# A change to a kernel

A Trainium2 kernel in Tile for eight cores. Each change is traced through the code before it is run; then its result is given, and at the end why.

## The inputs

From the reference program:

~~~python
D_MODEL = 2048
BATCH = 1
SEQ = 256
DEPTH = 1
D_CONV = 512
N_CONV_GROUPS = 4
D_ATT = 1024
N_HEADS = 8
HEAD_DIM = 128
D_CFM = 512
N_CFM_GROUPS = 4
D_MIX = D_CONV + D_ATT + D_CFM
D_IN = 3 * D_CONV + 3 * D_ATT + 2 * D_CFM
SHORT_CONV_W = 3
CFM_CONV_W = 31
MOBA_BLOCK = 256
MOBA_TOPK = 3
Q_CHUNK = 64
N_GROUPS = 4
EXPERTS_PER_GROUP = 8
N_EXPERTS = N_GROUPS * EXPERTS_PER_GROUP
TOPK_IN_GROUP = 2
D_EXPERT = 512
ROW_BLOCK = 128
EPS = 1e-6
NEG = -1e30
kernel_name = 'hymba_parallel_conv_moba_conformer_hmoe'
_drawn_inputs = setup_float32
def setup_float32(seed: int = 0) -> dict:
    key = jax.random.key(0)
    ks = jax.random.split(key, 20)
    L, D = DEPTH, D_MODEL
    def nrm(k, shape, scale):
        return jax.random.normal(k, shape, jnp.float32) * scale
    return {
        'x': nrm(ks[0], (BATCH, SEQ, D), 1.0),
        'norm1_g': 1.0 + nrm(ks[1], (L, D), 0.01),
        'w_in': nrm(ks[2], (L, D, D_IN), D ** -0.5),
        'conv_a_w': nrm(ks[3], (L, SHORT_CONV_W, D_CONV), SHORT_CONV_W ** -0.5),
        'conv_c_w': nrm(ks[4], (L, CFM_CONV_W, D_CFM), CFM_CONV_W ** -0.5),
        'conv_c_b': nrm(ks[5], (L, D_CFM), 0.01),
        'ln_c_g': 1.0 + nrm(ks[6], (L, D_CFM), 0.01),
        'ln_c_b': nrm(ks[7], (L, D_CFM), 0.01),
        'w_out': nrm(ks[8], (L, D_MIX, D), D_MIX ** -0.5),
        'norm2_g': 1.0 + nrm(ks[9], (L, D), 0.01),
        'router_g_w': nrm(ks[10], (L, D, N_GROUPS), D ** -0.5),
        'router_g_b': nrm(ks[11], (L, N_GROUPS), 0.01),
        'router_e_w': nrm(ks[12], (L, D, N_EXPERTS), D ** -0.5),
        'router_e_b': nrm(ks[13], (L, N_EXPERTS), 0.01),
        'w_gate': nrm(ks[14], (L, N_EXPERTS, D, D_EXPERT), D ** -0.5),
        'w_up': nrm(ks[15], (L, N_EXPERTS, D, D_EXPERT), D ** -0.5),
        'w_down': nrm(ks[16], (L, N_EXPERTS, D_EXPERT, D), D_EXPERT ** -0.5),
        'final_g': 1.0 + nrm(ks[17], (D,), 0.01),
    }
def setup_float32(seed=0):
    import zlib
    import numpy as np
    out = dict(_drawn_inputs(seed))
    spreads = {}
    factors = {'norm1_g': 2.909,
     'conv_c_b': 3.441,
     'ln_c_g': 14.004,
     'ln_c_b': 49.054,
     'norm2_g': 3.218,
     'router_g_b': 8.883,
     'router_e_b': 19.693,
     'final_g': 180.779}
    for name, (base, spread) in spreads.items():
        noise = np.random.default_rng([zlib.crc32(name.encode()), seed]).standard_normal(out[name].shape)
        drawn = base * np.exp(spread * noise) if base else spread * noise
        out[name] = __import__('jax').numpy.asarray(drawn.astype(out[name].dtype))
    for name, factor in factors.items():
        out[name] = (out[name] * factor).astype(out[name].dtype)
    return out
def setup_inputs():
    return {k: jnp.asarray(v).astype(jnp.bfloat16) for k, v in setup_float32(0).items()}
~~~

## The kernel

This version passes the check below. Parts that the changes do not touch are left out, as marked.

~~~python
import ml_dtypes
import numpy as np
import concourse.bass as bass
from concourse import mybir
BF = mybir.dt.bfloat16
F16 = mybir.dt.float16
F32 = mybir.dt.float32
ALU = mybir.AluOpType
ACTF = mybir.ActivationFunctionType
AX = mybir.AxisListType
AXES = ("core_a", "core_b", "hbm")
EPS = 1e-6
C = 64
NE = 4
def input_shard_spec():
    return {
        "conv_a_w": (None, None, AXES),
        "conv_c_w": (None, None, AXES),
        "conv_c_b": (None, AXES),
        "ln_c_g": (None, AXES),
        "ln_c_b": (None, AXES),
        "w_out": (None, None, AXES),
# ... lines 23 to 27 left out
    }
def _consts(nc):
    p = np.arange(128)
    ident = (p[:, None] == p[None, :]).astype(np.float32)
# ... lines 32 to 36 left out
    iota = np.broadcast_to(np.arange(C, dtype=np.float32), (128, C))
# ... lines 38 to 40 left out
    own = np.zeros((8, 128, 2, 32), np.float32)
# ... lines 42 to 45 left out
    own = own.reshape(8 * 128, 64).astype(ml_dtypes.bfloat16)
    slope = np.zeros((8, 128, 1), np.float32)
    for r in range(8):
        slope[r] = 2.0 ** (-(r + 1))
# ... lines 50 to 53 left out
        nc.inline_tensor(own, name="ktab_own"),
        nc.inline_tensor(slope.reshape(1024, 1), name="ktab_slope"),
    )
def kernel(tc, ins, outs):
    nc = tc.nc
    out = outs[0][0]
    tab_i, tab_b, tab_f, tab_own, tab_slope = _consts(nc)
    sy, act, dve, pool_e, pe = nc.sync, nc.scalar, nc.vector, nc.gpsimd, nc.tensor
    stream = []
    def load(out_ap, in_ap, depth=5):
        i = sy.dma_start(out=out_ap, in_=in_ap)
        if len(stream) >= depth:
            tc.add_manual_dep(
                i.ins,
                stream[-depth].ins.name,
                mybir.DependencyInfo(mybir.DependencyClass.Sync, mybir.DependencyReason.DATA),
                reason="stream depth",
            )
        stream.append(i)
# ... lines 73 to 75 left out
    ):
        st_lg = cst.tile([128, 2, 37], F32, name="lg")
        xn_all = cst.tile([128, 2, 8, 256], BF, name="xn_all")
        identb = cst.tile([128, 128], BF, name="identb")
        tabb = cst.tile([128, 128 + 64 + C], BF, name="tabb")
        tabf = cst.tile([128, 256], F32, name="tabf")
        own = cst.tile([128, 2, 32], BF, name="own")
        slope = cst.tile([128, 1], F32, name="slope")
        gT2 = cst.tile([128, 16], F32, name="gT2")
        rbias = cst.tile([128, 36], BF, name="rbias")
        tri, sel, iota = tabb[:, 0:128], tabb[:, 128:192], tabb[:, 192 : 192 + C]
        identf, grpf = tabf[:, 0:128], tabf[:, 128:256]
        gf = cst.tile([128, 512], BF, name="gf")
        onesb = cst.tile([128, 128], BF, name="onesb")
        onesf = cst.tile([128, 128], F32, name="onesf")
        act.dma_start(out=identb[:], in_=tab_i[:])
        x_sb = wp.tile([128, 2, 2048], BF, name="x_sb", tag="Xg0")
        xv = ins["x"][0].rearrange("(c p) d -> p c d", p=128)
        for q in range(4):
            load(x_sb[:, :, 512 * q : 512 * q + 512], xv[:, :, 512 * q : 512 * q + 512])
        pid_sp = sy.partition_id()
        pid_act = act.partition_id()
        pid_dve = dve.partition_id()
        pid_pool = pool_e.partition_id()
        epst = cst.tile([128, 1], F32, name="epst")
        act.preload_act_table_set("natural_log_exp_and_others")
        pool_e.memset(epst[:], EPS)
        pool_e.memset(onesb[:], 1.0)
        def rsqrt(dst, src, scale, part=slice(0, 128)):
            act.activation(dst, src, ACTF.Ln, bias=epst[part], scale=scale)
            act.activation(dst, dst, ACTF.Exp, scale=-0.5)
        pool_e.memset(onesf[:], 1.0)
        def load_expert(e, slot):
            gs = ins["w_gate"][0, e].rearrange("(p k) f -> p k f", p=128)
            us = ins["w_up"][0, e].rearrange("(p k) f -> p k f", p=128)
            ds_ = ins["w_down"][0, e].rearrange("(k p) f -> p k f", p=128)
            gt, dt_ = [], []
            for q in range(4):
                g = wp.tile([128, 4, 2, 512], BF, name="wgu", tag=f"{slot}g{q}")
                gt.append(g)
                for s in range(2):
                    k0 = 4 * q + 2 * s
                    load(g[:, 2 * s : 2 * s + 2, 0, :], gs[:, k0 : k0 + 2])
                    load(g[:, 2 * s : 2 * s + 2, 1, :], us[:, k0 : k0 + 2])
            for q in range(4):
                d = wp.tile([128, 4, 512], BF, name="wd", tag=f"{slot}d{q}")
                dt_.append(d)
                for s in range(2):
                    load(d[:, 2 * s : 2 * s + 2], ds_[:, 2 * s : 2 * s + 2, 512 * q : 512 * q + 512])
            return gt, dt_
        with tc.sbuf_pool(name="pa", bufs=1) as pa, tc.psum_pool(name="psa", bufs=8) as psp:
            def bank():
                return psp.tile([128, 512], F32, name="bk", tag="bk")
            def bankb():
                return psp.tile([128, 1024], BF, name="bkb", tag="bk")
            ln_src = pa.tile([1, 512], F32, name="ln_src")
            ln_dst = pa.tile([8, 512], F32, name="ln_dst")
            ac_src = pa.tile([128, 2, 256], BF, name="ac_src")
            ac_dst = pa.tile([128, 8, 2, 256], BF, name="ac_dst")
            yb_src = pa.tile([128, 256], F16, name="yb_src")
            yb_dst = pa.tile([128, 8, 256], F16, name="yb_dst")
            st_src = pa.tile([128, 2, 37], F32, name="st_src")
            st_dst = pa.tile([128, 8, 2, 37], F32, name="st_dst")
            xn_src = pa.tile([128, 2, 256], BF, name="xn_src")
# ... lines 140 to 146 left out
            gv = pa.tile([16, 128], BF, name="gv")
            act.dma_start(out=gv[:], in_=ins["norm1_g"][0].rearrange("(k p) -> k p", p=128))
            win = ins["w_in"][0].rearrange("(k p) c -> p k c", p=128)
            w12 = wp.tile([128, 16, 256], BF, name="w12", tag="Xg3")
            wq = wp.tile([128, 16, 128], BF, name="wq", tag="Xd0")
            wk = wp.tile([128, 16, 128], BF, name="wk", tag="Xd1")
            wv = wp.tile([128, 16, 128], BF, name="wv", tag="Xd2")
            wb = wp.tile([128, 16, 64], BF, name="wb", tag="Xd3")
            for dst, off, wid in (
                (w12[:, :, 0:64], 512, 64),
                (w12[:, :, 64:128], 4608, 64),
# ... lines 158 to 160 left out
                (wk[:], 2560, 128),
                (wv[:], 3584, 128),
                (wb[:], 0, 64),
            ):
                for h in range(2):
                    load(dst[:, 8 * h : 8 * h + 8], win[:, 8 * h : 8 * h + 8, bass.ds(pid_sp * wid + off, wid)])
            cw = pa.tile([31, 128], BF, name="cw")
            dve.memset(cw[:], 0.0)
            pool_e.dma_start(out=cw[28:31, 0:64], in_=ins["conv_a_w"][0])
            pool_e.dma_start(out=cw[:, 64:128], in_=ins["conv_c_w"][0])
            cvec = pa.tile([128, 3], BF, name="cvec")
            dve.memset(cvec[:], 0.0)
            for i, n in enumerate(("conv_c_b", "ln_c_g", "ln_c_b")):
                pool_e.dma_start(out=cvec[64:128, i : i + 1], in_=ins[n][0].rearrange("(p o) -> p o", o=1))
            act.dma_start(out=tabf[:], in_=tab_f[:])
            act.dma_start(out=tabb[:], in_=tab_b[:])
            act.dma_start(out=slope[:], in_=tab_slope[bass.ds(pid_act * 128, 128), :])
            for j in range(4):
                act.dma_start(out=gf[32 * j : 32 * j + 32], in_=ins["final_g"][512 * j : 512 * j + 512].rearrange("(o f) -> o f", o=1).to_broadcast([32, 512]))
            act.dma_start(out=own[:], in_=tab_own[bass.ds(pid_act * 128, 128), :].rearrange("p (c m) -> p c m", c=2))
            rw = pa.tile([128, 2, 36], BF, name="rw")
            pool_e.dma_start(out=rw[:, :, 0:4], in_=ins["router_g_w"][0].rearrange("(m p) e -> p m e", p=128))
            pool_e.dma_start(out=rw[:, :, 4:36], in_=ins["router_e_w"][0].rearrange("(m p) e -> p m e", p=128))
            pool_e.dma_start(out=rbias[:, 0:4], in_=ins["router_g_b"][0:1, :].to_broadcast([128, 4]))
            pool_e.dma_start(out=rbias[:, 4:36], in_=ins["router_e_b"][0:1, :].to_broadcast([128, 32]))
            g2l = pa.tile([128, 18], BF, name="g2l")
            pool_e.dma_start(
                out=g2l[:, 0:2],
                in_=ins["norm2_g"][0, bass.ds(pid_pool * 256, 256)].rearrange("(m p) -> p m", p=128),
            )
            pool_e.dma_start(out=g2l[:, 2:18], in_=ins["norm2_g"][0].rearrange("(p k) -> p k", p=128))
            gT = pa.tile([128, 16], F32, name="gT")
            cwT = pa.tile([128, 31], F32, name="cwT")
            cvf = pa.tile([128, 5], F32, name="cvf")
            R = pa.tile([128, 256], F32, name="R")
            hi = wp.tile([128, 16, 256], BF, name="hi", tag="Xg1")
            lo = wp.tile([128, 16, 256], BF, name="lo", tag="Xg2")
            scr = wp.tile([128, 2048], BF, name="scr", tag="Bd3")
            scr2 = wp.tile([128, 2048], BF, name="scr2", tag="Bd2")
            bias = pa.tile([128, 2, 256], F32, name="bias")
            g2f = pa.tile([128, 2], F32, name="g2f")
            rwg = pa.tile([128, 2, 36], F32, name="rwg")
            xl = pa.tile([128, 2, 256], BF, name="xl")
            wac = pa.tile([128, 8, 256], BF, name="wac")
            wyb = pa.tile([128, 8, 256], BF, name="wyb")
# ... lines 206 to 211 left out
            def fpa(name, w=256):
                return pa.tile([128, w], F32, name=name)
            ms = tc.manual_schedule(engines={mybir.EngineType.PE, mybir.EngineType.Activation, mybir.EngineType.DVE, mybir.EngineType.Pool})
            ms.__enter__()
            cbuf = wp.tile([128, 4, 256], F32, name="cbuf", tag="Bd1")
            zbuf = wp.tile([128, 1024], F32, name="zbuf", tag="Bd0")
            zp, dr = zbuf[:, 0:286], zbuf[:, 512:768]
            pT = pa.tile([128, 2, 256], F32, name="pT")
            pool_e.memset(zp[:, 0:30], 0.0)
            pool_e.memset(pT[:, 1, 0:128], 0.0)
            pool_e.tensor_copy(cvf[:, 0:3], cvec[:])
            pool_e.tensor_scalar(cvf[:, 3:5], cvec[:, 1:3], -1.0, None, ALU.mult)
            pool_e.iota(bias[:], [[-128, 2], [1, 256]], base=0, channel_multiplier=-1, allow_small_or_imprecise_dtypes=True)
            pool_e.tensor_scalar(bias[:], bias[:], slope[:], None, ALU.mult)
            pool_e.affine_select(
                out=bias[:], in_=bias[:], pattern=[[128, 2], [-1, 256]], compare_op=ALU.is_ge, fill=-1e30, base=0, channel_multiplier=1
            )
            pool_e.tensor_copy(g2f[:], g2l[:, 0:2])
            pool_e.tensor_copy(gT2[:], g2l[:, 2:18])
            for m in range(2):
                pool_e.tensor_scalar(rwg[:, m], rw[:, m], g2f[:, m : m + 1], None, ALU.mult)
            gps = bankb()
            pe.transpose(gps[:, 0:16], gv[:], identb[0:16, 0:16])
            dve.tensor_copy(gT[:], gps[:, 0:16])
            p1 = bank()
            def xpose(k):
                xt = bankb()
                for c in range(2):
                    pe.transpose(xt[:, c * 128 : c * 128 + 128], x_sb[:, c, 128 * k : 128 * k + 128], identb[:])
                act.activation(hi[:, k], xt[:, 0:256], ACTF.Copy, scale=gT[:, k : k + 1])
                dve.scalar_tensor_tensor(lo[:, k], xt[:, 0:256], gT[:, k : k + 1], hi[:, k], ALU.mult, ALU.subtract)
            def pstep(ps, w, k, mcols=128):
                pe.matmul(ps[0:mcols, 0:256], w[:, k], hi[:, k], start=(k == 0), stop=False)
                pe.matmul(ps[0:mcols, 0:256], w[:, k], lo[:, k], start=False, stop=(k == 15))
            LAG = 5
            for k in range(16 + LAG):
                if k < 16:
                    xpose(k)
                if k >= LAG:
                    pstep(p1, w12[:, :, 0:128], k - LAG)
            ss = pa.tile([128, 2], F32, name="ss")
            rstd = pa.tile([128, 2], F32, name="rstd")
            rstdq = pa.tile([128, 2], F32, name="rstdq")
            act.activation(scr[:], x_sb[:, 0], ACTF.Square, accum_out=ss[:, 0:1])
            dve.scalar_tensor_tensor(scr2[:], x_sb[:, 1], 1.0, x_sb[:, 1], ALU.mult, ALU.mult, accum_out=ss[:, 1:2])
            rsqrt(rstd[:], ss[:], 1.0 / 2048)
            for c in range(2):
                dve.tensor_scalar(dr[:, 128 * c : 128 * c + 128], identf, rstd[:, c : c + 1], None, ALU.mult)
            dve.tensor_scalar(rstdq[:], rstd[:], 128.0**-0.5, None, ALU.mult)
            p2 = bank()
            for k in range(12):
                pstep(p2, w12[:, :, 128:256], k)
            rps = bank()
            pe.matmul(rps[:, 0:256], onesf[:], dr, start=True, stop=True)
            act.copy(R[:], rps[:, 0:256])
            for k in range(12, 16):
                pstep(p2, w12[:, :, 128:256], k)
            cps = bankb()
            pe.transpose(cps[:, 0:31], cw[:], identb[0:31, 0:31])
            act.copy(cwT[:], cps[:, 0:31])
            t1, t2 = fpa("t1"), fpa("t2")
            dve.tensor_tensor(t1[:], p1[:, 0:256], R[:], ALU.mult)
            dve.tensor_tensor(t2[:], p2[:, 0:256], R[:], ALU.mult)
            hp = slice(64, 128)
            act.preload_act_table_set("sigmoid_and_others")
            act.activation(t2[hp], t2[hp], ACTF.Sigmoid)
            act.preload_act_table_set("natural_log_exp_and_others")
            dve.tensor_tensor(zp[:, 30:286], t1[:], t2[:], ALU.mult)
            zz = fpa("zz", 512)
            cv = zz[:, 0:256]
            cv2, cv3 = cbuf[:, 0], cbuf[:, 1]
            ND = 17
            dve.tensor_scalar(cv, zp[:, 30:286], cwT[:, 30:31], cvf[:, 0:1], ALU.mult, ALU.add)
            dve.tensor_scalar(cv2, zp[:, 29:285], cwT[:, 29:30], None, ALU.mult)
            for i, j in enumerate(range(28, 30 - ND, -1)):
                o = cv2 if i % 2 else cv
                dve.scalar_tensor_tensor(o, zp[:, j : j + 256], cwT[:, j : j + 1], o, ALU.mult, ALU.add)
            act.activation(cv3, zp[:, 0:256], ACTF.Copy, scale=cwT[:, 0:1])
            for j in range(1, 31 - ND):
                pr = cbuf[:, 2 + j % 2]
                act.activation(pr, zp[:, j : j + 256], ACTF.Copy, scale=cwT[:, j : j + 1])
                pool_e.tensor_tensor(cv3, cv3, pr, ALU.add)
            dve.tensor_tensor(cv, cv, cv2, ALU.add)
            dve.tensor_tensor(cv, cv, cv3, ALU.add)
            act.activation(zz[hp, 256:512], cv[hp], ACTF.Square)
            eB = load_expert(1, "B")
            pq = bank()
            for k in range(16):
                pstep(pq, wq, k)
            pk = bank()
            for k in range(16):
                pstep(pk, wk, k)
            qT, kT = fpa("qT"), fpa("kT")
            act.copy(qT[:], pq[:, 0:256])
            dve.tensor_tensor(kT[:], pk[:, 0:256], R[:], ALU.mult)
            lps = bank()
            pe.matmul(lps[0:1, :], onesf[hp, 0:1], zz[hp, :], start=True, stop=True)
            act.copy(ln_src[:], lps[0:1, :])
            n = cc.remote_dma_broadcast_einops(ln_dst[:], ln_src[:], remote_sem=s_ln, repeat="R p f -> S (R p) f")
            cc.wait_inc(s_ln, n, acquire=[ln_dst[:]])
            sm = pa.tile([128, 2, 256], F32, name="sm")
            mx = pa.tile([128, 2, 3], F32, name="mx")
            sc = [bank(), bank()]
            for c in range(2):
                wdt = 128 * (c + 1)
                pe.matmul(sc[c][:, 0:wdt], qT[:, 128 * c : 128 * c + 128], kT[:, 0:wdt], start=True, stop=True)
            for c in range(2):
                wdt = 128 * (c + 1)
                s = sm[:, c, 0:wdt]
                dve.scalar_tensor_tensor(s, sc[c][:, 0:wdt], rstdq[:, c : c + 1], bias[:, c, 0:wdt], ALU.mult, ALU.add)
                dve.tensor_reduce(mx[:, c, 0:1], s, AX.X, ALU.max, negate=True)
                act.activation(s, s, ACTF.Exp, bias=mx[:, c, 0:1], accum_out=mx[:, c, 1:2])
            for c in range(2):
                wdt = 128 * (c + 1)
                s = sm[:, c, 0:wdt]
                dve.reciprocal(mx[:, c, 2:3], mx[:, c, 1:2])
                dve.tensor_scalar(s, s, mx[:, c, 2:3], None, ALU.mult)
            v = pa.tile([128, 2, 128], F32, name="v")
            for c in range(2):
                pv = bank()
                for k in range(16):
                    pe.matmul(pv[:, 0:128], hi[:, k, 128 * c : 128 * c + 128], wv[:, k], start=(k == 0), stop=False)
                    pe.matmul(pv[:, 0:128], lo[:, k, 128 * c : 128 * c + 128], wv[:, k], start=False, stop=(k == 15))
                act.activation(v[:, c], pv[:, 0:128], ACTF.Copy, scale=rstd[:, c : c + 1])
            for c in range(2):
                for b in range(c + 1):
                    tp = bank()
                    pe.transpose(tp[:, 0:128], sm[:, c, 128 * b : 128 * b + 128], identf)
                    act.copy(pT[:, b, 128 * c : 128 * c + 128], tp[:, 0:128])
            p3 = bank()
            for k in range(8):
                pstep(p3, wb, k, 64)
            yps = bank()
            pe.matmul(yps[:, 0:256], v[:, 0], pT[:, 0], start=True, stop=False)
            pe.matmul(yps[:, 0:256], v[:, 1], pT[:, 1], start=False, stop=True)
            act.copy(yb_src[:], yps[:, 0:256])
            n = cc.remote_dma_broadcast_einops(yb_dst[:], yb_src[:], remote_sem=s_yb, repeat="R p f -> S p R f")
            cc.wait_inc(s_yb, n, acquire=[yb_dst[:]])
            for k in range(8, 16):
                pstep(p3, wb, k, 64)
            bg, yac = t1, t2
            lsum = bank()
            pe.matmul(lsum[:], onesf[0:8, :], ln_dst[:], start=True, stop=True)
            lw = fpa("lw", 512)
            var, zc = lw[hp, 0:256], lw[hp, 256:512]
            mean = zz[hp, 256:512]
            act.activation(mean, lsum[hp, 0:256], ACTF.Copy, scale=1.0 / 512)
            dve.tensor_tensor(var, mean, mean, ALU.mult)
            dve.scalar_tensor_tensor(var, lsum[hp, 256:512], 1.0 / 512, var, ALU.mult, ALU.subtract)
            dve.tensor_scalar(var, var, 0.0, None, ALU.max)
            dve.tensor_tensor(zc, cv[hp], mean, ALU.subtract)
            rsqrt(var, var, 1.0, hp)
            dve.tensor_tensor(zc, zc, var, ALU.mult)
            act.activation(var, zc, ACTF.Exp, scale=cvf[hp, 3:4], bias=cvf[hp, 4:5])
            dve.tensor_scalar(var, var, 1.0, None, ALU.add)
            dve.reciprocal(var, var)
            dve.tensor_scalar(zc, zc, cvf[hp, 1:2], cvf[hp, 2:3], ALU.mult, ALU.add)
            dve.tensor_tensor(bg[0:64], p3[0:64, 0:256], R[0:64], ALU.mult)
            dve.tensor_tensor(yac[0:64], bg[0:64], cv[0:64], ALU.mult)
            dve.tensor_tensor(yac[hp], zc, var, ALU.mult)
            act.copy(ac_src[:, 0], yac[:])
            dve.tensor_tensor(ac_src[:, 1], yac[:], ac_src[:, 0], ALU.subtract)
            n = cc.remote_dma_broadcast_einops(ac_dst[:], ac_src[:], remote_sem=s_ac, repeat="R p c f -> S p R c f")
            cc.wait_inc(s_ac, n, acquire=[ac_dst[:]])
            xnT = pa.tile([128, 2, 256], F32, name="xnT")
            dve.tensor_copy(xl[:], x_sb[:, :, bass.ds(pid_dve * 256, 256)])
            xps = [bank(), bank()]
            for m in range(2):
                for c in range(2):
                    pe.matmul(xps[m][:, 128 * c : 128 * c + 128], xl[:, c, 128 * m : 128 * m + 128], identb[:], start=(c == 0), stop=False, skip_group_check=True)
            for m in range(2):
                for r in range(8):
                    pe.matmul(xps[m][:, 0:256], wyb[:, r, 128 * m : 128 * m + 128], yb_dst[:, r], start=False, stop=False, skip_group_check=True)
            for m in range(2):
                for r in range(8):
                    for hl in range(2):
                        pe.matmul(xps[m][:, 0:256], wac[:, r, 128 * m : 128 * m + 128], ac_dst[:, r, hl], start=False, stop=(r == 7 and hl == 1), skip_group_check=True)
                if m == 0:
                    act.copy(xnT[:, m], xps[m][:, 0:256])
                else:
                    dve.tensor_copy(xnT[:, m, 0:128], xps[m][:, 0:128])
                    act.copy(xnT[:, m, 128:256], xps[m][:, 128:256])
# ... lines 394 to 414 left out
        ):
            def bank():
                return psp.tile([128, 512], F32, name="bk", tag="bk")
            def bankb():
                return psp.tile([128, 1024], BF, name="bkb", tag="bk")
            eX = load_expert(2, "X")
            eC = load_expert(3, "A")
            experts = [eA, eB, eX, eC]
            lg = st_lg
            rstd2 = pb.tile([128, 2], F32, name="rstd2")
            rsqrt(rstd2[:], lg[:, :, 36], 1.0 / 2048)
            for c in range(2):
                dve.scalar_tensor_tensor(lg[:, c, 0:36], lg[:, c, 0:36], rstd2[:, c : c + 1], rbias[:], ALU.mult, ALU.add)
            gm = pb.tile([128, 2, 1], F32, name="gm")
            dve.tensor_reduce(gm[:], lg[:, :, 0:4], AX.X, ALU.max)
            eg = pb.tile([128, 2, 4], F32, name="eg")
            dve.tensor_tensor(eg[:], lg[:, :, 0:4], gm[:].to_broadcast([128, 2, 4]), ALU.subtract)
            pen = pb.tile([128, 2, 4], F32, name="pen")
            dve.tensor_scalar(pen[:], eg[:], 0.0, -1e30, ALU.is_lt, ALU.mult)
            act.activation(eg[:], eg[:], ACTF.Exp)
            le = pb.tile([128, 2, 32], F32, name="le")
            mx8 = pb.tile([128, 2, 8], F32, name="mx8")
            for c in range(2):
                dve.tensor_tensor(
                    le[:, c].rearrange("p (g e) -> p g e", g=4),
                    lg[:, c, 4:36].rearrange("p (g e) -> p g e", g=4),
                    pen[:, c, :, None].to_broadcast([128, 4, 8]),
                    ALU.add,
                )
                dve.max(mx8[:, c], le[:, c])
            lel = pb.tile([128, 2, NE], F32, name="lel")
            dve.tensor_copy(lel[:], le[:, :, bass.ds(pid_dve * NE, NE)])
            m1 = pb.tile([128, 2, NE], F32, name="m1")
            m2 = pb.tile([128, 2, NE], F32, name="m2")
            A = pb.tile([128, 2, NE], F32, name="A")
            Ab = pb.tile([128, 2, NE], BF, name="Ab")
            G = pb.tile([128, 2, NE], F32, name="G")
            bc = [128, 2, NE]
            dve.tensor_tensor(m1[:], lel[:], mx8[:, :, 0:1].to_broadcast(bc), ALU.is_equal)
            dve.tensor_tensor(m2[:], lel[:], mx8[:, :, 1:2].to_broadcast(bc), ALU.is_equal)
            dve.tensor_tensor(m2[:], m2[:], m1[:], ALU.is_gt)
            dve.tensor_tensor(Ab[:], m1[:], m2[:], ALU.add)
            dve.tensor_tensor(A[:], m1[:], m2[:], ALU.add)
            pp = bank()
            pe.matmul(pp[:, 0:NE], tri, Ab[:, 0], start=True, stop=True)
            pe.matmul(pp[:, NE : 2 * NE], onesb[:], Ab[:, 0], start=True, stop=False)
            pe.matmul(pp[:, NE : 2 * NE], tri, Ab[:, 1], start=False, stop=True)
            pos = pb.tile([128, 2, NE], F32, name="pos")
            dve.scalar_tensor_tensor(
                pos[:].rearrange("p c e -> p (c e)"), pp[:, 0 : 2 * NE], 1.0, A[:].rearrange("p c e -> p (c e)"), ALU.add, ALU.mult
            )
            dve.tensor_scalar(pos[:], pos[:], -1.0, None, ALU.add)
            P = pb.tile([128, 2, NE, C], BF, name="P")
            GPd = pb.tile([128, 2, NE, 2, C], BF, name="GPd")
            for c in range(2):
                for e in range(NE):
                    (pool_e if c else dve).tensor_scalar(P[:, c, e], iota, pos[:, c, e : e + 1], rstd2[:, c : c + 1], ALU.is_equal, ALU.mult)
            pg = pb.tile([128, 2, 1], F32, name="pg")
            dve.tensor_reduce(pg[:], eg[:], AX.X, ALU.add)
            e2 = pb.tile([128, 2, 1], F32, name="e2")
            dve.tensor_tensor(e2[:], mx8[:, :, 1:2], mx8[:, :, 0:1], ALU.subtract)
            act.activation(e2[:], e2[:], ACTF.Exp)
            gg = pb.tile([128, 2, 2], F32, name="gg")
            dve.scalar_tensor_tensor(gg[:, :, 0:1], e2[:], 1.0, pg[:], ALU.add, ALU.mult)
            dve.reciprocal(gg[:, :, 0:1], gg[:, :, 0:1])
            dve.tensor_tensor(gg[:, :, 1:2], gg[:, :, 0:1], e2[:], ALU.mult)
            dve.tensor_tensor(m1[:], m1[:], gg[:, :, 0:1].to_broadcast(bc), ALU.mult)
            dve.tensor_tensor(m2[:], m2[:], gg[:, :, 1:2].to_broadcast(bc), ALU.mult)
            dve.tensor_tensor(G[:], m1[:], m2[:], ALU.add)
            h2T = pb.tile([128, 16, NE, C], BF, name="h2T")
            xnf = xn_all[:].rearrange("p c r f -> p c (r f)")
            for k in range(16):
                hp_ = bank()
                for c in range(2):
                    pe.matmul(hp_[:, 0 : NE * C], xnf[:, c, bass.DynSlice(k, 128, step=16)], P[:, c].rearrange("p e s -> p (e s)"), start=(c == 0), stop=(c == 1))
# ... lines 490 to 497 left out
            gpt = pb.tile([128, NE, 256], BF, name="gpt")
# ... lines 499 to 503 left out
            y_sb = pb.tile([128, NE, 4, 256], BF, name="y_sb")
            def gate_up(e):
# ... lines 506 to 516 left out
                sg = pb.tile([128, 256], F32, name="sg")
                sl = act.activation(sg[:], gu[:, 0:256], ACTF.Silu)
                if e == 3:
                    ld = act.preload_act_table_set("natural_log_exp_and_others")
                    tc.add_manual_dep(
                        ld.ins, sl.ins.name, mybir.DependencyInfo(mybir.DependencyClass.NoSync, mybir.DependencyReason.DATA), reason="table order"
                    )
                hb = pb.tile([128, 256], BF, name="hb")
# ... lines 525 to 528 left out
                hT = pb.tile([128, 2, 2, C], BF, name="hT")
                dve.tensor_copy(hT[:].rearrange("p a b s -> p (a b s)"), ht[:, 0:256])
                return hT
            def down(e, q, hT, dst, i, width=256):
                _, wdt_ = experts[e]
                yp = bank()
                for f in range(4):
                    h, fi = f // 2, f % 2
                    for dh in range(2):
                        pe.matmul(yp[64 * dh : 64 * dh + 64, 0:256], hT[:, fi, h], wdt_[q][:, f, 256 * dh : 256 * dh + 256], start=(f == 0), stop=(f == 3))
                if i % 2:
                    act.copy(dst, yp[:, 0:256])
                else:
                    dve.tensor_copy(dst, yp[:, 0:256])
# ... lines 543 to 546 left out
            rs_dst = wp.tile([128, 4, 2, 512], BF, name="rs_dst", tag="Bg0")
            rs_src = wp.tile([128, 4, 2, 512], BF, name="rs_src", tag="Bg1")
            fall = wp.tile([128, 8, 512], BF, name="fall", tag="Bg2")
            fo = pb.tile([128, 512], BF, name="fo")
            def scatter(q, banks, es, last):
                for e in es:
                    for c in range(2):
# ... lines 554 to 567 left out
            ) as cc:
                fin = psf.tile([128, 512], F32, name="fin")
# ... lines 570 to 594 left out
                f1 = pb.tile([128, 1], F32, name="f1")
                fs = bank()
                act.activation(fs[:], fin[:], ACTF.Square, accum_out=f1[:])
                fg = pb.tile([128, 512], F32, name="fg")
# ... lines 599 to 601 left out
                r3 = pb.tile([128, 1], F32, name="r3")
# ... lines 603 to 613 left out
~~~

## The check

Each version is built for the chip and then run in the instruction-level simulator with its race detector on. The run must end, and the outputs must be finite and agree with the reference within bounds. A version can fail by a data race, a semaphore race, a deadlock, NaN or inf, wrong values, a read of memory that it has not written, or a refusal by the build. The simulator fills memory that was never written with NaN and refuses most reads of bytes that still belong to an earlier tile. Tile gives a tile its slot at its first write; tiles of one tag take their slots in the order in which the code first writes them, while other ready work may be reordered; a deadlock over slots is found when the kernel is built. The race detector takes semaphore waits and drains, with what follows from them, as order. Queue order serves between TensorE's matmuls and transposes, except in the row-tile case below; on another engine it does not order a compute instruction's write after an earlier compute instruction's read, whatever the distance. It also counts as data races, when nothing orders them, two engines on one PSUM bank and 32-partition quadrant, reads included; two matmuls from different row tiles of one tiling mode into one bank and quadrant; and two Pool instructions in which different Q7 cores both read or both write the same 16 partitions, the cores being counted from each operand's start partition. A wait on an engine's compute instruction covers its earlier compute instructions. Most reads of SBUF or PSUM bytes last written under another tensor's name are refused, padding included.

## Change 1, to the kernel above

~~~diff
--- before.py
+++ after.py
@@ -94,7 +94,6 @@
         for q in range(4):
             load(x_sb[:, :, 512 * q : 512 * q + 512], xv[:, :, 512 * q : 512 * q + 512])
         pid_sp = sy.partition_id()
-        pid_act = act.partition_id()
         pid_dve = dve.partition_id()
         pid_pool = pool_e.partition_id()
         epst = cst.tile([128, 1], F32, name="epst")
@@ -162,6 +161,14 @@
                 (wv[:], 3584, 128),
                 (wb[:], 0, 64),
             ):
+                if off == 1536:
+                    sy.dma_start(out=tabf[:], in_=tab_f[:])
+                    sy.dma_start(out=slope[:], in_=tab_slope[bass.ds(pid_sp * 128, 128), :])
+                if off == 3584:
+                    sy.dma_start(out=tabb[:], in_=tab_b[:])
+                    sy.dma_start(out=own[:], in_=tab_own[bass.ds(pid_sp * 128, 128), :].rearrange("p (c m) -> p c m", c=2))
+                    for j in range(4):
+                        sy.dma_start(out=gf[32 * j : 32 * j + 32], in_=ins["final_g"][512 * j : 512 * j + 512].rearrange("(o f) -> o f", o=1).to_broadcast([32, 512]))
                 for h in range(2):
                     load(dst[:, 8 * h : 8 * h + 8], win[:, 8 * h : 8 * h + 8, bass.ds(pid_sp * wid + off, wid)])
             cw = pa.tile([31, 128], BF, name="cw")
@@ -172,12 +179,6 @@
             dve.memset(cvec[:], 0.0)
             for i, n in enumerate(("conv_c_b", "ln_c_g", "ln_c_b")):
                 pool_e.dma_start(out=cvec[64:128, i : i + 1], in_=ins[n][0].rearrange("(p o) -> p o", o=1))
-            act.dma_start(out=tabf[:], in_=tab_f[:])
-            act.dma_start(out=tabb[:], in_=tab_b[:])
-            act.dma_start(out=slope[:], in_=tab_slope[bass.ds(pid_act * 128, 128), :])
-            for j in range(4):
-                act.dma_start(out=gf[32 * j : 32 * j + 32], in_=ins["final_g"][512 * j : 512 * j + 512].rearrange("(o f) -> o f", o=1).to_broadcast([32, 512]))
-            act.dma_start(out=own[:], in_=tab_own[bass.ds(pid_act * 128, 128), :].rearrange("p (c m) -> p c m", c=2))
             rw = pa.tile([128, 2, 36], BF, name="rw")
             pool_e.dma_start(out=rw[:, :, 0:4], in_=ins["router_g_w"][0].rearrange("(m p) e -> p m e", p=128))
             pool_e.dma_start(out=rw[:, :, 4:36], in_=ins["router_e_w"][0].rearrange("(m p) e -> p m e", p=128))
@@ -221,15 +222,15 @@
             pool_e.memset(pT[:, 1, 0:128], 0.0)
             pool_e.tensor_copy(cvf[:, 0:3], cvec[:])
             pool_e.tensor_scalar(cvf[:, 3:5], cvec[:, 1:3], -1.0, None, ALU.mult)
+            pool_e.tensor_copy(g2f[:], g2l[:, 0:2])
+            pool_e.tensor_copy(gT2[:], g2l[:, 2:18])
+            for m in range(2):
+                pool_e.tensor_scalar(rwg[:, m], rw[:, m], g2f[:, m : m + 1], None, ALU.mult)
             pool_e.iota(bias[:], [[-128, 2], [1, 256]], base=0, channel_multiplier=-1, allow_small_or_imprecise_dtypes=True)
             pool_e.tensor_scalar(bias[:], bias[:], slope[:], None, ALU.mult)
             pool_e.affine_select(
                 out=bias[:], in_=bias[:], pattern=[[128, 2], [-1, 256]], compare_op=ALU.is_ge, fill=-1e30, base=0, channel_multiplier=1
             )
-            pool_e.tensor_copy(g2f[:], g2l[:, 0:2])
-            pool_e.tensor_copy(gT2[:], g2l[:, 2:18])
-            for m in range(2):
-                pool_e.tensor_scalar(rwg[:, m], rw[:, m], g2f[:, m : m + 1], None, ALU.mult)
             gps = bankb()
             pe.transpose(gps[:, 0:16], gv[:], identb[0:16, 0:16])
             dve.tensor_copy(gT[:], gps[:, 0:16])
@@ -258,6 +259,7 @@
             for c in range(2):
                 dve.tensor_scalar(dr[:, 128 * c : 128 * c + 128], identf, rstd[:, c : c + 1], None, ALU.mult)
             dve.tensor_scalar(rstdq[:], rstd[:], 128.0**-0.5, None, ALU.mult)
+            dve.tensor_copy(xl[:], x_sb[:, :, bass.ds(pid_dve * 256, 256)])
             p2 = bank()
             for k in range(12):
                 pstep(p2, w12[:, :, 128:256], k)
@@ -277,24 +279,6 @@
             act.activation(t2[hp], t2[hp], ACTF.Sigmoid)
             act.preload_act_table_set("natural_log_exp_and_others")
             dve.tensor_tensor(zp[:, 30:286], t1[:], t2[:], ALU.mult)
-            zz = fpa("zz", 512)
-            cv = zz[:, 0:256]
-            cv2, cv3 = cbuf[:, 0], cbuf[:, 1]
-            ND = 17
-            dve.tensor_scalar(cv, zp[:, 30:286], cwT[:, 30:31], cvf[:, 0:1], ALU.mult, ALU.add)
-            dve.tensor_scalar(cv2, zp[:, 29:285], cwT[:, 29:30], None, ALU.mult)
-            for i, j in enumerate(range(28, 30 - ND, -1)):
-                o = cv2 if i % 2 else cv
-                dve.scalar_tensor_tensor(o, zp[:, j : j + 256], cwT[:, j : j + 1], o, ALU.mult, ALU.add)
-            act.activation(cv3, zp[:, 0:256], ACTF.Copy, scale=cwT[:, 0:1])
-            for j in range(1, 31 - ND):
-                pr = cbuf[:, 2 + j % 2]
-                act.activation(pr, zp[:, j : j + 256], ACTF.Copy, scale=cwT[:, j : j + 1])
-                pool_e.tensor_tensor(cv3, cv3, pr, ALU.add)
-            dve.tensor_tensor(cv, cv, cv2, ALU.add)
-            dve.tensor_tensor(cv, cv, cv3, ALU.add)
-            act.activation(zz[hp, 256:512], cv[hp], ACTF.Square)
-            eB = load_expert(1, "B")
             pq = bank()
             for k in range(16):
                 pstep(pq, wq, k)
@@ -302,19 +286,48 @@
             for k in range(16):
                 pstep(pk, wk, k)
             qT, kT = fpa("qT"), fpa("kT")
-            act.copy(qT[:], pq[:, 0:256])
-            dve.tensor_tensor(kT[:], pk[:, 0:256], R[:], ALU.mult)
+            v = pa.tile([128, 2, 128], F32, name="v")
+            sc = [bank(), bank()]
+            def value(c):
+                pv = bank()
+                for k in range(16):
+                    pe.matmul(pv[:, 0:128], hi[:, k, 128 * c : 128 * c + 128], wv[:, k], start=(k == 0), stop=False)
+                    pe.matmul(pv[:, 0:128], lo[:, k, 128 * c : 128 * c + 128], wv[:, k], start=False, stop=(k == 15))
+                return pv
+            pv = [value(0)]
+            for c in range(2):
+                wdt = 128 * (c + 1)
+                pe.matmul(sc[c][:, 0:wdt], qT[:, 128 * c : 128 * c + 128], kT[:, 0:wdt], start=True, stop=True)
+            pv.append(value(1))
+            zz = fpa("zz", 512)
+            cv = zz[:, 0:256]
+            cv2, cv3 = cbuf[:, 0], cbuf[:, 1]
+            sm = pa.tile([128, 2, 256], F32, name="sm")
+            mx = pa.tile([128, 2, 3], F32, name="mx")
+            ND = 21
+            act.activation(cv3, zp[:, 0:256], ACTF.Copy, scale=cwT[:, 0:1])
+            for j in range(1, 31 - ND):
+                pr = cbuf[:, 2 + j % 2]
+                act.activation(pr, zp[:, j : j + 256], ACTF.Copy, scale=cwT[:, j : j + 1])
+                pool_e.tensor_tensor(cv3, cv3, pr, ALU.add)
+                if j == 3:
+                    act.copy(qT[:], pq[:, 0:256])
+            dve.tensor_scalar(cv, zp[:, 30:286], cwT[:, 30:31], cvf[:, 0:1], ALU.mult, ALU.add)
+            dve.tensor_scalar(cv2, zp[:, 29:285], cwT[:, 29:30], None, ALU.mult)
+            for i, j in enumerate(range(28, 30 - ND, -1)):
+                o = cv2 if i % 2 else cv
+                dve.scalar_tensor_tensor(o, zp[:, j : j + 256], cwT[:, j : j + 1], o, ALU.mult, ALU.add)
+                if i == 12:
+                    dve.tensor_tensor(kT[:], pk[:, 0:256], R[:], ALU.mult)
+            dve.tensor_tensor(cv, cv, cv2, ALU.add)
+            dve.tensor_tensor(cv, cv, cv3, ALU.add)
+            act.activation(zz[hp, 256:512], cv[hp], ACTF.Square)
+            eB = load_expert(1, "B")
             lps = bank()
             pe.matmul(lps[0:1, :], onesf[hp, 0:1], zz[hp, :], start=True, stop=True)
             act.copy(ln_src[:], lps[0:1, :])
             n = cc.remote_dma_broadcast_einops(ln_dst[:], ln_src[:], remote_sem=s_ln, repeat="R p f -> S (R p) f")
             cc.wait_inc(s_ln, n, acquire=[ln_dst[:]])
-            sm = pa.tile([128, 2, 256], F32, name="sm")
-            mx = pa.tile([128, 2, 3], F32, name="mx")
-            sc = [bank(), bank()]
-            for c in range(2):
-                wdt = 128 * (c + 1)
-                pe.matmul(sc[c][:, 0:wdt], qT[:, 128 * c : 128 * c + 128], kT[:, 0:wdt], start=True, stop=True)
             for c in range(2):
                 wdt = 128 * (c + 1)
                 s = sm[:, c, 0:wdt]
@@ -322,24 +335,21 @@
                 dve.tensor_reduce(mx[:, c, 0:1], s, AX.X, ALU.max, negate=True)
                 act.activation(s, s, ACTF.Exp, bias=mx[:, c, 0:1], accum_out=mx[:, c, 1:2])
             for c in range(2):
+                act.activation(v[:, c], pv[c][:, 0:128], ACTF.Copy, scale=rstd[:, c : c + 1])
+            for c in range(2):
                 wdt = 128 * (c + 1)
                 s = sm[:, c, 0:wdt]
                 dve.reciprocal(mx[:, c, 2:3], mx[:, c, 1:2])
                 dve.tensor_scalar(s, s, mx[:, c, 2:3], None, ALU.mult)
-            v = pa.tile([128, 2, 128], F32, name="v")
-            for c in range(2):
-                pv = bank()
-                for k in range(16):
-                    pe.matmul(pv[:, 0:128], hi[:, k, 128 * c : 128 * c + 128], wv[:, k], start=(k == 0), stop=False)
-                    pe.matmul(pv[:, 0:128], lo[:, k, 128 * c : 128 * c + 128], wv[:, k], start=False, stop=(k == 15))
-                act.activation(v[:, c], pv[:, 0:128], ACTF.Copy, scale=rstd[:, c : c + 1])
+            p3 = bank()
+            for k in range(10):
+                pstep(p3, wb, k, 64)
             for c in range(2):
                 for b in range(c + 1):
                     tp = bank()
                     pe.transpose(tp[:, 0:128], sm[:, c, 128 * b : 128 * b + 128], identf)
                     act.copy(pT[:, b, 128 * c : 128 * c + 128], tp[:, 0:128])
-            p3 = bank()
-            for k in range(8):
+            for k in range(10, 13):
                 pstep(p3, wb, k, 64)
             yps = bank()
             pe.matmul(yps[:, 0:256], v[:, 0], pT[:, 0], start=True, stop=False)
@@ -347,9 +357,18 @@
             act.copy(yb_src[:], yps[:, 0:256])
             n = cc.remote_dma_broadcast_einops(yb_dst[:], yb_src[:], remote_sem=s_yb, repeat="R p f -> S p R f")
             cc.wait_inc(s_yb, n, acquire=[yb_dst[:]])
-            for k in range(8, 16):
+            for k in range(13, 16):
                 pstep(p3, wb, k, 64)
             bg, yac = t1, t2
+            lo64 = slice(0, 64)
+            dve.tensor_tensor(bg[lo64], p3[lo64, 0:256], R[lo64], ALU.mult)
+            dve.tensor_tensor(yac[lo64], bg[lo64], cv[lo64], ALU.mult)
+            act.copy(ac_src[lo64, 0], yac[lo64])
+            dve.tensor_tensor(ac_src[lo64, 1], yac[lo64], ac_src[lo64, 0], ALU.subtract)
+            xps = [bank(), bank()]
+            for m in range(2):
+                for c in range(2):
+                    pe.matmul(xps[m][:, 128 * c : 128 * c + 128], xl[:, c, 128 * m : 128 * m + 128], identb[:], start=(c == 0), stop=False, skip_group_check=True)
             lsum = bank()
             pe.matmul(lsum[:], onesf[0:8, :], ln_dst[:], start=True, stop=True)
             lw = fpa("lw", 512)
@@ -362,23 +381,14 @@
             dve.tensor_tensor(zc, cv[hp], mean, ALU.subtract)
             rsqrt(var, var, 1.0, hp)
             dve.tensor_tensor(zc, zc, var, ALU.mult)
-            act.activation(var, zc, ACTF.Exp, scale=cvf[hp, 3:4], bias=cvf[hp, 4:5])
-            dve.tensor_scalar(var, var, 1.0, None, ALU.add)
-            dve.reciprocal(var, var)
-            dve.tensor_scalar(zc, zc, cvf[hp, 1:2], cvf[hp, 2:3], ALU.mult, ALU.add)
-            dve.tensor_tensor(bg[0:64], p3[0:64, 0:256], R[0:64], ALU.mult)
-            dve.tensor_tensor(yac[0:64], bg[0:64], cv[0:64], ALU.mult)
-            dve.tensor_tensor(yac[hp], zc, var, ALU.mult)
-            act.copy(ac_src[:, 0], yac[:])
-            dve.tensor_tensor(ac_src[:, 1], yac[:], ac_src[:, 0], ALU.subtract)
+            act.preload_act_table_set("silu_and_others")
+            act.activation(yac[hp], zc, ACTF.Silu, scale=cvf[hp, 1:2], bias=cvf[hp, 2:3])
+            act.preload_act_table_set("natural_log_exp_and_others")
+            act.copy(ac_src[hp, 0], yac[hp])
+            dve.tensor_tensor(ac_src[hp, 1], yac[hp], ac_src[hp, 0], ALU.subtract)
             n = cc.remote_dma_broadcast_einops(ac_dst[:], ac_src[:], remote_sem=s_ac, repeat="R p c f -> S p R c f")
             cc.wait_inc(s_ac, n, acquire=[ac_dst[:]])
             xnT = pa.tile([128, 2, 256], F32, name="xnT")
-            dve.tensor_copy(xl[:], x_sb[:, :, bass.ds(pid_dve * 256, 256)])
-            xps = [bank(), bank()]
-            for m in range(2):
-                for c in range(2):
-                    pe.matmul(xps[m][:, 128 * c : 128 * c + 128], xl[:, c, 128 * m : 128 * m + 128], identb[:], start=(c == 0), stop=False, skip_group_check=True)
             for m in range(2):
                 for r in range(8):
                     pe.matmul(xps[m][:, 0:256], wyb[:, r, 128 * m : 128 * m + 128], yb_dst[:, r], start=False, stop=False, skip_group_check=True)
@@ -421,19 +431,19 @@
             eC = load_expert(3, "A")
             experts = [eA, eB, eX, eC]
             lg = st_lg
-            rstd2 = pb.tile([128, 2], F32, name="rstd2")
+            rstd2 = cst.tile([128, 2], F32, name="rstd2")
             rsqrt(rstd2[:], lg[:, :, 36], 1.0 / 2048)
             for c in range(2):
                 dve.scalar_tensor_tensor(lg[:, c, 0:36], lg[:, c, 0:36], rstd2[:, c : c + 1], rbias[:], ALU.mult, ALU.add)
-            gm = pb.tile([128, 2, 1], F32, name="gm")
+            gm = cst.tile([128, 2, 1], F32, name="gm")
             dve.tensor_reduce(gm[:], lg[:, :, 0:4], AX.X, ALU.max)
-            eg = pb.tile([128, 2, 4], F32, name="eg")
+            eg = cst.tile([128, 2, 4], F32, name="eg")
             dve.tensor_tensor(eg[:], lg[:, :, 0:4], gm[:].to_broadcast([128, 2, 4]), ALU.subtract)
-            pen = pb.tile([128, 2, 4], F32, name="pen")
+            pen = cst.tile([128, 2, 4], F32, name="pen")
             dve.tensor_scalar(pen[:], eg[:], 0.0, -1e30, ALU.is_lt, ALU.mult)
             act.activation(eg[:], eg[:], ACTF.Exp)
-            le = pb.tile([128, 2, 32], F32, name="le")
-            mx8 = pb.tile([128, 2, 8], F32, name="mx8")
+            le = cst.tile([128, 2, 32], F32, name="le")
+            mx8 = cst.tile([128, 2, 8], F32, name="mx8")
             for c in range(2):
                 dve.tensor_tensor(
                     le[:, c].rearrange("p (g e) -> p g e", g=4),
@@ -442,13 +452,13 @@
                     ALU.add,
                 )
                 dve.max(mx8[:, c], le[:, c])
-            lel = pb.tile([128, 2, NE], F32, name="lel")
+            lel = cst.tile([128, 2, NE], F32, name="lel")
             dve.tensor_copy(lel[:], le[:, :, bass.ds(pid_dve * NE, NE)])
-            m1 = pb.tile([128, 2, NE], F32, name="m1")
-            m2 = pb.tile([128, 2, NE], F32, name="m2")
-            A = pb.tile([128, 2, NE], F32, name="A")
-            Ab = pb.tile([128, 2, NE], BF, name="Ab")
-            G = pb.tile([128, 2, NE], F32, name="G")
+            m1 = cst.tile([128, 2, NE], F32, name="m1")
+            m2 = cst.tile([128, 2, NE], F32, name="m2")
+            A = cst.tile([128, 2, NE], F32, name="A")
+            Ab = cst.tile([128, 2, NE], BF, name="Ab")
+            G = cst.tile([128, 2, NE], F32, name="G")
             bc = [128, 2, NE]
             dve.tensor_tensor(m1[:], lel[:], mx8[:, :, 0:1].to_broadcast(bc), ALU.is_equal)
             dve.tensor_tensor(m2[:], lel[:], mx8[:, :, 1:2].to_broadcast(bc), ALU.is_equal)
@@ -459,7 +469,7 @@
             pe.matmul(pp[:, 0:NE], tri, Ab[:, 0], start=True, stop=True)
             pe.matmul(pp[:, NE : 2 * NE], onesb[:], Ab[:, 0], start=True, stop=False)
             pe.matmul(pp[:, NE : 2 * NE], tri, Ab[:, 1], start=False, stop=True)
-            pos = pb.tile([128, 2, NE], F32, name="pos")
+            pos = cst.tile([128, 2, NE], F32, name="pos")
             dve.scalar_tensor_tensor(
                 pos[:].rearrange("p c e -> p (c e)"), pp[:, 0 : 2 * NE], 1.0, A[:].rearrange("p c e -> p (c e)"), ALU.add, ALU.mult
             )
@@ -468,13 +478,13 @@
             GPd = pb.tile([128, 2, NE, 2, C], BF, name="GPd")
             for c in range(2):
                 for e in range(NE):
-                    (pool_e if c else dve).tensor_scalar(P[:, c, e], iota, pos[:, c, e : e + 1], rstd2[:, c : c + 1], ALU.is_equal, ALU.mult)
-            pg = pb.tile([128, 2, 1], F32, name="pg")
+                    (pool_e if c and e > 1 else dve).tensor_scalar(P[:, c, e], iota, pos[:, c, e : e + 1], rstd2[:, c : c + 1], ALU.is_equal, ALU.mult)
+            pg = cst.tile([128, 2, 1], F32, name="pg")
             dve.tensor_reduce(pg[:], eg[:], AX.X, ALU.add)
-            e2 = pb.tile([128, 2, 1], F32, name="e2")
+            e2 = cst.tile([128, 2, 1], F32, name="e2")
             dve.tensor_tensor(e2[:], mx8[:, :, 1:2], mx8[:, :, 0:1], ALU.subtract)
             act.activation(e2[:], e2[:], ACTF.Exp)
-            gg = pb.tile([128, 2, 2], F32, name="gg")
+            gg = cst.tile([128, 2, 2], F32, name="gg")
             dve.scalar_tensor_tensor(gg[:, :, 0:1], e2[:], 1.0, pg[:], ALU.add, ALU.mult)
             dve.reciprocal(gg[:, :, 0:1], gg[:, :, 0:1])
             dve.tensor_tensor(gg[:, :, 1:2], gg[:, :, 0:1], e2[:], ALU.mult)
~~~

### Trace

1. The hunks in order.
 - `pid_act` goes.
 - The `tabf`, `slope`, `tabb`, `own` and `gf` loads move to the sync queue, inside the weight loop at `off == 1536` and `off == 3584`, indexed by `pid_sp`; the ACT-queue loads are removed.
 - The Pool work on `g2f`, `gT2` and `rwg` moves before the `bias` iota.
 - `xl` is copied earlier on DVE.
 - The convolution block and `eB` move down, with `ND` 17 to 21.
 - `v`, `sc`, `value(c)`, the score matmuls, `sm` and `mx` move up; `act.copy(qT...)` goes to `j == 3` and the `kT` write to `i == 12`.
 - The `v` scaling moves up to directly after the exponentials; `p3` is split 10/3/3.
 - The low half of `ac_src` is built early, and the residual `xps` matmuls move up.
 - The exp/reciprocal gate becomes `ACTF.Silu` with table preloads.
 - Small router tiles move from `pb` to `cst`; two `P` builds move from Pool to DVE.

2. Constant loads. Does the condition `off == 1536` fire? Visible tuples show offsets 512, 4608, 2560, 3584 and 0. The one for `wq` is in left-out lines; from D_IN the attention columns begin at 3 * 512 = 1536, and 2560 and 3584 follow at steps of 1024, so `wq` at 1536 fits. 3584 is printed (`wv`). Each condition would fire once, before that tuple's two loads. First readers are `identf` in `dr`, `slope` in the bias scaling and `tri` in the router, all later in the code than the writes, so the tracked dependencies cover them. `pid_sp` lives on the issuing engine. No printed use of `pid_act` remains.

3. Pool reorder. `g2f` and `gT2` read `g2l`, and `rwg` reads `rw` and `g2f`; the DMA writes come earlier in the code. `bias` keeps its order iota, scale, select. Pool operands are all SBUF, which suits the Trainium skill's PSUM page, under which GpSimd cannot touch PSUM.

4. `xl`. `dve.tensor_copy(xl[:], x_sb[:, :, bass.ds(pid_dve * 256, 256)])` stands after the `x_sb` loads. For core 7 the slice is 1792:2048, inside 2048. Its reader, the `xps` matmul, comes later.

5. Convolution tap counts, `ND = 21`. ACT and Pool take tap 0 and `range(1, 10)`, that is 0 to 9. DVE takes 30, 29 and `range(28, 9, -1)`, that is 28 to 10, 19 trips. Total 10 + 21 = 31, each tap once. At i = 0, `o` is `cv`; at i = 1 it is `cv2`; at i = 18, `cv`. `j == 3` and `i == 12` both occur, so the `qT` and `kT` writes are issued once each.

6. Query and key. Who writes `qT` and `kT` before the score matmul reads them? The order in the new code is:
 - `qT, kT = fpa("qT"), fpa("kT")`, which only names the tiles;
 - `pv = [value(0)]`;
 - `pe.matmul(sc[c][:, 0:wdt], qT[:, 128 * c : 128 * c + 128], kT[:, 0:wdt], start=True, stop=True)` for c = 0 (width 128) and c = 1 (width 256);
 - `pv.append(value(1))`;
 - then, inside the convolution loops, `act.copy(qT[:], pq[:, 0:256])` and `dve.tensor_tensor(kT[:], pk[:, 0:256], R[:], ALU.mult)`.
 
 No earlier line writes either tile: both are new tiles of `pa` under names used nowhere above.

7. Could the manual schedule make the writes come first anyway? The `manual_schedule` block names PE, Activation, DVE and Pool, so the order on each engine is the code's. Between engines, dependencies are drawn from the access history as instructions are traced. When the score matmul is traced, `qT` has no writer, so no read-after-write edge exists. When `act.copy(qT...)` is traced, the earlier matmul is a reader, so the edge drawn runs the other way: the copy waits for the matmul. The matmul therefore comes before the copy on every schedule. No manual dependency in the printed lines reverses this. The same holds for `kT`: its write at `i == 12` follows the read.

8. What does the matmul meet? A tile gets its slot at its first write, and neither tile has been written. The read has no data of its own: 128 x 128 fp32 of `qT` and 128 x 128 of `kT` at c = 0. That is memory never written under that name. If the read is allowed, the simulator's fill is NaN and it would spread through `sc`, `sm`, `pT` and `yps`; the unwritten read is met earlier.

9. PSUM slots. Tag `bk` has 8. Around the scores the live tiles are `pq`, `pk`, `pv[0]`, `sc[0]`, `sc[1]`, `pv[1]`, then `lps` as seventh and `p3` as eighth. By the first `tp`, `pq`, `pk` and `lps` have readers that do not wait on `tp`, so slots come free. No cycle shows here.

10. Early `ac_src` and `xps`. Rows 0:64 are written from `p3`, `R` and `cv`, rows 64:128 from the Silu path, and the broadcast comes after both halves. Two-input DVE operands share the start partition, 0 or 64. In `xps[m]`, the c = 0 matmul has `start=True` and c = 1 has `start=False` on other columns, whose bits the first cleared, so they overwrite; the later accumulations stay in code order.

11. Silu. `silu(zc * g + b)` equals (zc·g + b) / (1 + exp(-(zc·g + b))), the value that was built by hand. The table load precedes it and the exp/log set is loaded back afterwards.

12. Router. The tiles moved to `cst` have distinct names and are small; the full space total cannot be formed. `P` is built on Pool for c = 1, e = 2 and 3 and on DVE otherwise, into disjoint slices; every slice is written.

13. Weighing. The one fault is the score matmul reading `qT` and `kT` ahead of their only writers, and it holds on every schedule. Its form could be a refusal at build because the tile has no slot, or NaN downstream; the plainest class is the read of unwritten memory. The forecast is a failure as such a read.

Verdict before the run: it reads memory that it has not written, or goes out of bounds (chance of passing: 6 in 100).

### Result

The version read memory that it had not written, or went out of bounds.

~~~text
concourse.bass_interp.WorkerFailure: Worker process crashed during simulation: 1 (exit code 1), 2 (exit code 1), 3 (exit code 1), 4 (exit code 1), 5 (exit code 1), 6 (exit code 1), 7 (exit code 1), 8 (exit code 1)
Worker 1 raised RuntimeError: Attempt to read data for sbuf tensor qT_503 (id: 69) accessed memory that's uninitialized
(The other workers' errors are in this exception's `raised`, and on stderr.)
~~~

## Trying a fix

Steps 6 to 8 found this: the named tensor `qT_503` is `qT`, read by the `sc` matmul before `act.copy(qT[:], ...)` writes it. `kT` shares the slip. The repair moves the score matmuls and `value(1)` below both writes, leaving the `j == 3` and `i == 12` placements alone.

~~~diff
--- before.py
+++ after.py
@@ -296,8 +296,4 @@
                 return pv
             pv = [value(0)]
-            for c in range(2):
-                wdt = 128 * (c + 1)
-                pe.matmul(sc[c][:, 0:wdt], qT[:, 128 * c : 128 * c + 128], kT[:, 0:wdt], start=True, stop=True)
-            pv.append(value(1))
             zz = fpa("zz", 512)
             cv = zz[:, 0:256]
@@ -320,4 +316,8 @@
                 if i == 12:
                     dve.tensor_tensor(kT[:], pk[:, 0:256], R[:], ALU.mult)
+            for c in range(2):
+                wdt = 128 * (c + 1)
+                pe.matmul(sc[c][:, 0:wdt], qT[:, 128 * c : 128 * c + 128], kT[:, 0:wdt], start=True, stop=True)
+            pv.append(value(1))
             dve.tensor_tensor(cv, cv, cv2, ALU.add)
             dve.tensor_tensor(cv, cv, cv3, ALU.add)
~~~

Both writes now precede the score matmuls, so the reads wait for them. The convolution block issues nothing on PE, so its order stays `pq`, `pk`, `value(0)`, scores, `value(1)`, `lps`, and the `bk` tiles keep their order. The `qT` and `kT` writes need only `pq`, `pk` and `R`, so no cycle arises. No space is added. What remains is a fault hidden by the first, in the Silu gate, the early `ac_src` half or the left-out lines. Chance of passing: 87 in 100.

The patched version passed the check.

The run confirms that both writes now reach the score matmuls; no hunk was tested alone, and the patched version was not run on a chip. It cures the fault and gives up nothing of the change. Hoisting both writes above the scores would also mend it, but lose their places. The forecast's "need only `pq`, `pk` and `R`" holds for data; in engine order they also follow earlier taps.

## Why change 1 failed

The deciding rule, no read before the bytes are written, comes from the check. Dependencies follow the order in which the code is traced, so a write further down gives an earlier read nothing to wait for.

In the kernel before the change both writes preceded the score matmuls, and that protected them.

The fault would reach a chip too: by the code the scores would be computed from whatever those SBUF bytes held (not run).

The trace in hindsight. The forecast was right, and by the real cause; steps 6 to 8 decided it.

Step 2 inferred the `wq` offset 1536 from the input sizes and the visible offsets, since its tuple stands in left-out lines. Step 13 left open a build refusal or NaN; the result settles that the simulator refused the read. The trace named no second fault, and the patched version shows that the remaining moves together pass the check.

To carry over. When a read is moved up or a write moved down, find for each operand the lines that write the bytes read, and check that they stand above the read in the code.
